# A change to a kernel

A Trainium2 kernel in raw Bass. Each change is traced through the code before it is run; then its result is given, and at the end why.

## The inputs

From the reference program:

~~~python
D_MODEL = 1024
BATCH = 1
SEQ = 512
DEPTH = 2
GRID_W = 64
CHUNK = 128
EPS = 1e-6
MIX_WIDTH = D_MODEL
RET_HEADS = 8
RET_DH = (MIX_WIDTH // 2) // RET_HEADS
RET_WIDTH = RET_HEADS * RET_DH
ROPE_BASE = 10000.0
NA_HEADS = 8
NA_DH = (MIX_WIDTH // 2) // NA_HEADS
NA_WIDTH = NA_HEADS * NA_DH
NA_WIN_R = 8
NA_WIN_C = 16
NA_QBLK = 16
AB_IN_DIM = 4 * RET_WIDTH + 3 * NA_WIDTH
SSD_INNER = 2 * D_MODEL
SSD_HEADDIM = 64
SSD_HEADS = SSD_INNER // SSD_HEADDIM
SSD_GROUPS = 4
SSD_HPG = SSD_HEADS // SSD_GROUPS
SSD_STATE = 128
SSD_CONV = 5
SSD_XBC = SSD_INNER + 2 * SSD_GROUPS * SSD_STATE
SSD_IN_DIM = SSD_INNER + SSD_XBC + 2 * SSD_HEADS
FFN_DIM = 2816
FFN_CONV = 3
N_EVEN = (DEPTH + 1) // 2
N_ODD = DEPTH // 2
CHUNK_2 = 64
N_MIXERS = 4
N_A = len(range(0, DEPTH, N_MIXERS))
N_B = len(range(1, DEPTH, N_MIXERS))
N_C = len(range(2, DEPTH, N_MIXERS))
N_D = len(range(3, DEPTH, N_MIXERS))
Q_BLOCK = 128
MLA_HEADS = 16
MLA_NOPE = 64
MLA_ROPE = 32
MLA_V = 64
def setup_inputs(seed=0):
    out = dict(first_inputs(seed))
    for name, value in second_inputs(seed + 1).items():
        if name != "x":
            out[name + "_2"] = value
    return out
def setup_inputs(seed=0):
    import zlib
    import numpy as np
    out = dict(_drawn_inputs(seed))
    spreads = {}
    factors = {'c_conv_b': 2.952,
     'norm_mix_2': 6.07,
     'norm_ffn_2': 3.682,
     'mla_q_norm_2': 8.0,
     'mla_kv_norm_2': 8.0,
     'mla_q_gain_2': 8.0,
     'mla_k_gain_2': 8.0,
     'mlstm_head_norm_2': 8.0}
    for name, (base, spread) in spreads.items():
        noise = np.random.default_rng([zlib.crc32(name.encode()), seed]).standard_normal(out[name].shape)
        drawn = base * np.exp(spread * noise) if base else spread * noise
        out[name] = __import__('jax').numpy.asarray(drawn.astype(out[name].dtype))
    for name, factor in factors.items():
        out[name] = (out[name] * factor).astype(out[name].dtype)
    return out
~~~

## The kernel

This version passes the check below. Parts that the changes do not touch are left out, as marked.

~~~python
import math
from contextlib import ExitStack
import numpy as np
import concourse.bass as bass
from concourse import mybir
F32 = mybir.dt.float32
F32R = mybir.dt.float32r
ALU = mybir.AluOpType
ACT = mybir.ActivationFunctionType
AX = mybir.AxisListType
P = 128
SEQ = 512
# ... lines 13 to 17 left out
BLOCK = 8 * P
# ... lines 19 to 21 left out
ROWS = SEQ // GRID_W
# ... lines 23 to 26 left out
MLA_HEADS, MLA_QK, MLA_NOPE, MLA_ROPE = 16, 96, 64, 32
Q_RANK, KV_RANK = 384, 256
# ... lines 29 to 58 left out
TABLES = {"base": [("ident", P), ("ones", P)],
          "ab": [("blk64", P), ("centre", P), ("cos", SEQ), ("sin", SEQ), ("dist", WIDE - 1), ("namask", 3 * 256)],
          "step": [("stepF", WIDE), ("stepB", WIDE)],
          "mla": [("mmask", SEQ), ("mcos", SEQ), ("msin", SEQ), ("half", P)]}
TABLE_WORDS = {k: sum(n for _, n in v) for k, v in TABLES.items()}
RPB_READ = 48 * 15
def shape_tables():
# ... lines 66 to 68 left out
    def angles(half, base_row, rows):
        inv = (f(1.0) / (f(10000.0) ** (np.arange(half, dtype=f) / f(half)))).astype(f)
# ... lines 71 to 73 left out
        for r in range(rows):
            c[base_row + r], s[base_row + r] = cos[r % half], sin[r % half]
# ... lines 76 to 89 left out
    t = {"ident": np.eye(P), "ones": np.ones((P, P)),
# ... lines 91 to 95 left out
         "half": p // HD == np.arange(P)[None, :] // HD}
    return {k: np.concatenate([t[n].astype(f) for n, _ in v], 1) for k, v in TABLES.items()}
class At:
    def __init__(self, base, r=None, step=4):
        self.base, self.r, self.step = base, r, step
    def __add__(self, k):
        return At(self.base + k, self.r, self.step)
    def half(self):
# ... lines 104 to 109 left out
def tiles(eng, lo, hi, group=4):
    trips = (hi - lo) // group
    if trips >= 2:
        with eng.Fori(0, trips) as r:
# ... lines 114 to 118 left out
def build(nc, A, stop=None):
    with ExitStack() as ctx:
        sems = {}
        def sem(name):
            if name not in sems:
                sems[name] = ctx.enter_context(nc.semaphore(name))
            return sems[name]
# ... lines 126 to 158 left out
        bank = [ctx.enter_context(nc.psum_tensor(f"bank{i}", [P, SEQ], F32)) for i in range(8)]
        def tile(m, lo=0, hi=P):
# ... lines 161 to 191 left out
        def const(v, lo=0, hi=P):
            i = CONSTS[v]
            return stats[lo:hi, i:i + 1]
        def ordered(name):
            steps = [0]
            def step(eng, instruction):
                steps[0] += 1
                instruction.then_inc(sem(name), 1)
                eng.wait_ge(sem(name), steps[0])
# ... lines 201 to 208 left out
                .then_inc(sem(f"w_loaded{slot}"), 16)
        def sp_stream(sp):
            sp_load(sp, At(2))
            sp_load(sp, At(3))
            rows, query = FIRST["c_in"] + 17, FIRST["mla_q"]
            for i in map(At, range(4, 32)):
                sp.wait_ge(sem("w_used"), i.value(1, -3))
                sp_load(sp, i)
                if i.base >= 22 and i.base < 30:
                    sp_rotary(sp, i.base - 22)
            sp_shift(sp)
            for lo, hi in ((32, rows), (rows, Z0 + 5), (Z0 + 5, Z0 + 18), (Z0 + 18, query + 4), (query + 4, query + 9),
                           (query + 9, first_pair(0) + 2)):
                if lo == rows:
                    sp.wait_ge(sem("rows_stored"), 16)
# ... lines 224 to 237 stand in the diff
                sp_pairs(sp, f)
                rest = FIRST[f"mlp_down{f}"] + 4
                for i in tiles(sp, rest, NBLOCKS if f else first_pair(1) + 2):
                    sp.wait_ge(sem("w_used"), i.value(1, extra(rest) - 3))
                    sp_load(sp, i)
        def sp_rotary(sp, n):
            sp.wait_ge(sem("ab_read"), 8)
            if n >= 2:
                sp.wait_ge(sem("rot_done"), n - 1)
            out, src = rot_swap(n), tile(ROTARY[n])
            for lo in range(0, P, 32):
                a = lo + 32 if lo // 32 % 2 == 0 else lo - 32
                sp.dma_start(out[lo:lo + 32, :], src[a:a + 32, :]).then_inc(sem(f"moved{n % 2}"), 16)
        def sp_shift(sp):
            sp.wait_ge(sem("v_turned"), 4)
            for lo, x in ((0, 0), (HD, 1)):
                sp.dma_start(vs_na[lo:lo + HD, 0:6 * SEQ].rearrange("p (t x s) -> p t x s", t=3, x=2)[:, :, 1, :],
# ... lines 255 to 275 stand in the diff
                ssd_load(sp, 5)
            ssd_load(sp, 2 * j + 6)
            ssd_load(sp, 2 * j + 7)
        def act_split(act, i):
            if i.base >= NBLOCKS:
                return
            slot = i.base % 4
            act.wait_ge(sem(f"w_loaded{slot}"), i.quarter().value(16, 16))
            act.activation(whi[:, slot * BLOCK:(slot + 1) * BLOCK], wraw[:, slot * BLOCK:(slot + 1) * BLOCK],
                           ACT.Copy).then_inc(sem("w_hi"), 1)
        def act_split_quarter(act, i, q):
            at = i % 4 * BLOCK + q * 2 * P
            act.wait_ge(sem(f"w_loaded{i % 4}"), i // 4 * 16 + 16)
            ins = act.activation(whi[:, at:at + 2 * P], wraw[:, at:at + 2 * P], ACT.Copy)
            if q == 3:
# ... lines 291 to 304 left out
        def act_first_half(act):
            half = BLOCK // 2
            act.wait_ge(sem("w_loaded0"), 16)
            act.activation(whi[:, 0:half], wraw[:, 0:half], ACT.Copy).then_inc(sem("first_half"), 1)
            act.activation(whi[:, half:BLOCK], wraw[:, half:BLOCK], ACT.Copy).then_inc(sem("w_hi"), 1)
        def dve_first_half(dve):
            half = BLOCK // 2
            dve.wait_ge(sem("first_half"), 1)
            dve.tensor_tensor(wlo[:, 0:half], wraw[:, 0:half], whi[:, 0:half], ALU.subtract).then_inc(sem("first_half"), 1)
            dve.wait_ge(sem("w_hi"), 1)
            dve.tensor_tensor(wlo[:, half:BLOCK], wraw[:, half:BLOCK], whi[:, half:BLOCK], ALU.subtract)\
# ... lines 316 to 354 left out
        def act_rsqrt(act, src, dst, scale, eps, done, lo=0, hi=P, power=-0.5):
            act_order(act, act.activation(dst, src, ACT.Ln, bias=const(eps, lo, hi), scale=scale))
            act.activation(dst, dst, ACT.Exp, scale=power).then_inc(sem(done), 1)
        X_PIECES = (0, 2, 4)
        def act_norm(act, n):
            g, g0 = NORM_G[n]
            for m in range(KT):
                if n == 0:
                    if m == 0:
                        act.wait_ge(sem("moved0"), 32)
                    elif m in X_PIECES:
                        act.wait_ge(sem(f"moved{X_PIECES.index(m)}"), 16)
# ... lines 367 to 454 left out
        def dve_scaled(dve, name, m, norm, out, done, scale=None, view=None, hi=P):
# ... lines 456 to 458 left out
            src, by = bank[m.base % 4][0:hi, :], rstd[0:hi, :]
            if view:
                src, by = src.rearrange(view, r=ROWS), by.rearrange(view, r=ROWS)
            if scale is None:
                dve.tensor_tensor(out, src, by, ALU.mult).then_inc(sem(done), 1)
            else:
                dve.scalar_tensor_tensor(out=out, in0=src, scalar=scale, in1=by, op0=ALU.mult, op1=ALU.mult)\
# ... lines 466 to 545 left out
        def dve_columns(dve, src, n):
            dve.wait_ge(sem("column_turned"), n)
            dve_order(dve, dve.tensor_copy(stats[:, 4:4 + NT], src))
# ... lines 549 to 556 left out
        def wait_up(eng, name, m):
            eng.wait_ge(sem("w_used"), m.value(1, FIRST[name] + 1 + extra(FIRST[name])))
        def act_high(act, name, k):
            src, ready, _ = MIXERS[name]
# ... lines 561 to 564 left out
            act.activation(ahi[:, c:c + SEQ], src(k), ACT.Copy).then_inc(sem("a_hi"), 1)
# ... lines 566 to 644 left out
        def wait_down(eng, name, K, d, m):
            if m < KT - 1:
                eng.wait_ge(sem("down_done"), 7 * d + m + 1)
            else:
                eng.wait_ge(sem("w_used"), FIRST[name] + K + extra(FIRST[name]))
# ... lines 650 to 753 left out
        def act_ffn_up(act, f):
            b0 = FIRST[f"up{f}"]
            for lo, hi in ((0, 4), (4, 40), (40, 44)):
                for m in tiles(act, lo, hi):
# ... lines 758 to 763 left out
                    if m.base >= 4:
                        act.wait_ge(sem("ffn_hidden"), m.half().value(1, 22 * f - 1))
# ... lines 766 to 770 left out
        def dve_ffn_up(dve, f):
            b0 = FIRST[f"up{f}"]
            for lo, hi in ((0, 4), (4, 40), (40, 44)):
                for m in tiles(dve, lo, hi):
# ... lines 775 to 792 left out
                    if m.base % 2 == 1:
                        p = m.half()
# ... lines 795 to 821 left out
        SUM_AT = {"s1": 0, "s2": 1, "s3": 2, "s4": 3}
# ... lines 823 to 837 left out
        HALF_N = SEQ // 2
# ... lines 839 to 847 left out
        def wait_block(eng, f, n, second):
            i = first_pair(f) + 2 * n + second
            eng.wait_ge(sem(f"w_loaded{i % 4}"), i // 4 * 16 + 16)
        def quarter_hi(f, q, n):
            freed, half = {"a11": (4, 0), "s1": (4, 1), "a12": (5, 0), "s2": (5, 1), "s3": (2, 0), "s4": (2, 1),
                           "a22": (3, n % 2)}[q]
            a = (FIRST[f"mlp_up{f}"] + freed) % 4 * BLOCK + half * QUARTER
            return whi[:, a:a + QUARTER]
        def quarter_low(q, n):
            if q == "a22" and n % 2:
                return odd_lo[:, :]
            a = ("a11", "s1", "a12", "s2", "s3", "s4", "a22").index(q) * QUARTER
            return quarter_lo[:, a:a + QUARTER]
        def pair_bank(n, c):
            return bank[3 * (n % 2) + "xwz".index(c)][:, 0:HALF_N]
        def pair_tile(n, second, half):
            return tile(PLAIN + 2 * n + second)[:, half * HALF_N:(half + 1) * HALF_N]
# ... lines 865 to 885 left out
        def act_mlp_up(act, f):
# ... lines 887 to 897 left out
            def high(q, n):
# ... lines 899 to 902 left out
                if q in SUM_AT:
                    act.wait_ge(sem("sum_dve"), summed(f, q, n))
                    src = sum_raw(q)
                else:
                    wait_block(act, f, n, q == "a22")
                    src = block_raw(f, n, q)
                act.activation(quarter_hi(f, q, n), src, ACT.Copy).then_inc(sem("w_hi"), 1)
# ... lines 910 to 995 left out
        def dve_mlp_up(dve, f):
            name, norm = f"mlp_up{f}", 5 + 2 * f
            g, g0 = NORM_G[norm]
            def tokens(t):
                half = slice(0, HALF_N) if t == "t4" else slice(HALF_N, SEQ)
# ... lines 1001 to 1007 left out
                for j in range(4):
                    less = over_a[:, j * SEQ + HALF_N:(j + 1) * SEQ] if t == "t3" else mT[:, token("t1" if t == "t2" else "t2", j)]
                    ins = dve.scalar_tensor_tensor(out=mT[:, token(t, j)], in0=xt(4 + j)[:, half], scalar=col(g, g0 + 4 + j),
                                                   in1=less, op0=ALU.mult, op1=ALU.subtract)
                ins.then_inc(sem("sum_dve"), 1)
            def token_lows(t):
                dve.wait_ge(sem("sum_copied"), COPIES * f + 1 + TOKEN_SUMS.index(t) + 1)
# ... lines 1015 to 1033 left out
            def low(q, n):
                dve.wait_ge(sem("w_hi"), split(f, q, n))
                src = sum_raw(q) if q in SUM_AT else block_raw(f, n, q)
                dve.tensor_tensor(quarter_low(q, n), src, quarter_hi(f, q, n), ALU.subtract).then_inc(sem("w_lo"), 1)
# ... lines 1038 to 1103 left out
        def pe_mlp_up(pe, f, norm):
            pe_up(pe, f"mlp_up{f}", norm, [(2, 4, None, 0), (4, PLAIN, "mlp_relu", 32 * f - 3)])
            def product(q, n, c, start=False):
# ... lines 1107 to 1111 left out
                for j in range(4):
                    if t:
                        ah, al = tok_hi[:, token(t, j)], tok_lo[:, token(t, j)]
                    else:
                        half = slice(HALF_N, SEQ) if q == "s4" else slice(0, HALF_N)
                        ah, al = (a[:, half] for a in hn_parts(j if q == "a11" else 4 + j))
# ... lines 1118 to 1177 left out
        def pe_scores(pe, n0, items, n, before):
            before(pe, n)
            it = items[n]
            if it["max_before"]:
                pe.wait_ge(sem("item_max"), n0 + it["max_before"])
            if it["head_before"]:
                pe.wait_ge(sem("head_max"), n0 + it["head_before"])
            for e in range(2):
                if e == 1 and it["turned_before"]:
                    pe.wait_ge(sem("item_turned"), n0 + it["turned_before"])
# ... lines 1188 to 1192 left out
        def pe_softmax(pe, n0, items, soft, turned, turn_banks, first, before, hook, begun, part=None, turn_ahead=False):
            N = len(items)
            lo, hi = part or (0, N + 3)
            def turn(n):
                w = items[n]["w"]
                first(pe, n)
                if n >= 2:
                    pe.wait_ge(sem("item_turned"), n0 + n - 1)
                for e in range(2):
                    pe.wait_ge(sem("item_normed"), 2 * (n0 + n) + e + 1)
# ... lines 1203 to 1205 left out
                mm.then_inc(sem("item_transposed"), 1)
            def values(n):
                it = items[n]
                w = it["w"]
                pe.wait_ge(sem("item_turned"), n0 + n + 1)
                it["free"](pe)
                for c in range(w // P):
                    for e in range(2):
                        a = e * w + c * P
                        mm = pe.matmul(it["out"][e], it["v"][e][c], turned(n)[:, a:a + P], start=c == 0, stop=c == w // P - 1)
                mm.then_inc(sem("item_valued"), 1)
            for n in range(lo, hi):
                if begun <= n < N:
                    pe_scores(pe, n0, items, n, before)
# ... lines 1220 to 1222 left out
                hook(pe, n, "values")
                if n >= 3:
                    values(n - 3)
# ... lines 1226 to 1229 left out
        def act_softmax(act, n0, items, soft, turned, turn_banks, hook, part=None):
            N = len(items)
            lo, hi = part or (0, N + 3)
            for n in range(lo, hi):
                if 0 <= n - 2 < N:
                    m = n - 2
                    w = items[m]["w"]
                    act.wait_ge(sem("item_transposed"), n0 + m + 1)
                    if m >= 2:
                        act.wait_ge(sem("item_valued"), n0 + m - 1)
# ... lines 1240 to 1244 left out
                    ins.then_inc(sem("item_turned"), 1)
                if n < N:
                    w = items[n]["w"]
                    act.wait_ge(sem("item_max"), n0 + n + 1)
# ... lines 1249 to 1252 left out
        def dve_softmax(dve, n0, items, soft, ready, hook, part=None):
            N = len(items)
            lo, hi = part or (0, N + 1)
            for n in range(lo, hi):
                if n < N:
# ... lines 1258 to 1260 left out
                    if n >= 3:
                        dve.wait_ge(sem("item_transposed"), n0 + n - 2)
                    for e in range(2):
                        dve.wait_ge(sem("item_scored"), 2 * (n0 + n) + (2 if it["shared"] else e + 1))
# ... lines 1265 to 1271 left out
                    dve.wait_ge(sem("head_max"), n0 + n + 1)
                    if it["minus"] is None:
                        dve.tensor_scalar(stat(0, n, 0, 2), stat(2, n, 0, 2), -1.0, None, ALU.mult).then_inc(sem("item_max"), 1)
                    else:
                        dve.tensor_tensor(stat(0, n, 0, 2), stat(2, n, 0, 2), it["minus"], ALU.mult).then_inc(sem("item_max"), 1)
                if n >= 1:
                    m = n - 1
                    w = items[m]["w"]
                    dve.wait_ge(sem("item_exp"), 2 * (n0 + m) + 2)
# ... lines 1281 to 1378 left out
        ROTARY = (0, 4, 1, 5, 2, 6, 3, 7)
        def rot_swap(n):
            return sq[:, 0:SEQ] if n == 7 else mT[:, (2 + n % 2) * SEQ:(3 + n % 2) * SEQ]
        def dve_rotary(dve, n, parts=(0, 1, 2)):
# ... lines 1383 to 1386 left out
            if 0 in parts:
                dve.wait_ge(sem(f"moved{n % 2}"), (32, 16)[n % 2] + 64 * (n // 2 + 1))
# ... lines 1389 to 1460 left out
        def dve_retention(dve):
            for s in range(16):
# ... lines 1463 to 1474 left out
                if s in (6, 7, 10):
                    dve_rotary(dve, 7, ((6, 7, 10).index(s),))
# ... lines 1477 to 1532 left out
        def na_item(n):
            j, b = divmod(n, 4)
            chunks = [SHIFT.index(KEY0[b]), SHIFT.index(KEY0[b] + P)]
# ... lines 1536 to 1542 left out
        NA_ITEMS = [na_item(n) for n in range(16)]
# ... lines 1544 to 1621 left out
        def ab_ready(eng, k):
            if k.base < 4:
                eng.wait_ge(sem("gn_done"), k.base + 1)
            else:
                eng.wait_ge(sem("na_out"), k.base - 3)
        def ab_src(k):
            return tile(RV + k.base) if k.base < 4 else tile(NV + k.base - 4)
        def ab_free(pe, m):
            if m == 4:
                pe.wait_ge(sem("gn_rstd"), 4)
            if m == 0:
                pe.wait_ge(sem("item_max"), 15)
            if m in (1, 5):
                pe.wait_ge(sem("item_max"), 16)
            if m == 2:
                pe.wait_ge(sem("item_turned"), 16)
# ... lines 1638 to 1690 left out
        def c_tiles(eng, lo, hi):
            return map(At, range(lo, hi)) if lo == 1 else tiles(eng, lo, hi)
# ... lines 1693 to 1811 left out
        def ssd_load(eng, h):
            s = A["cs"]
            src = bass.AP(tensor=s.tensor, offset=s.offset + h * SEQ, ap=[[0, P], [32 * SEQ, 2], [1, SEQ]])
            dst = ssd_row(h, 0, 2).rearrange("p (d s) -> p d s", d=2)
            eng.dma_start(dst, src).then_inc(sem(f"decay_loaded{h % 6}"), 16)
# ... lines 1817 to 1878 left out
        def pe_ssd(pe):
# ... lines 1880 to 1909 left out
            for q in range(2 * SSD_HEADS):
                value(q)
                if q in Z_STEPS:
                    i = Z_STEPS.index(q)
# ... lines 1914 to 1985 left out
        def dve_ssd(dve):
# ... lines 1987 to 1997 left out
            for q in range(64):
# ... lines 1999 to 2005 left out
                if q - 2 in Z_STEPS and Z_STEPS.index(q - 2) % 2 == 1:
                    dve_z(dve, 2 + Z_STEPS.index(q - 2) // 2)
# ... lines 2008 to 2016 left out
        def ssd_ready(eng, k):
            eng.wait_ge(sem("ssd_out"), k.value(1, 1))
# ... lines 2019 to 2033 left out
            a = (26 + n % 6 * 2 + e) * SEQ
            return arena[:, a:a + SEQ]
        def mla_stat(kind, n, e, count=1):
            c = (4, 12, 20, 24)[kind] + n % (4, 4, 2, 2)[kind] * 2 + e
            return stats[:, c:c + count]
        def q_plain(j, lo=0, hi=P):
            return tile(j, lo, hi)
        def q_turned_rope(g, lo=0, hi=P):
            return tile(8 + g, lo, hi)
        def k_plain(j, lo=0, hi=P):
            return tile(12 + j, lo, hi)
        def k_rope(g, lo=0, hi=P):
            return tile(20 + g, lo, hi)
        def mla_turned(n):
# ... lines 2048 to 2054 stand in the diff
            return over_a[lo:hi, 2 * SEQ:3 * SEQ]
        def mla_sin(i):
            return over_a[:, (3 - i % 2 * 2) * SEQ:(4 - i % 2 * 2) * SEQ]
        def mla_rq(j):
            return sq[:, 0:SEQ] if j % 2 == 0 else rstd[:, :]
        def hn_tile(i):
            return over_hn[:, i * SEQ:(i + 1) * SEQ]
        def q_rope(g):
            return hn_tile(5 + g)
        def rope_squares(g, x):
            return hn_tile((9, 13)[g % 2] + x)
        def pair_squares(s):
            return hn_tile(s % 3)
        q_scale, q_minus = (over_hn[:, 15 * SEQ + i * 64:15 * SEQ + (i + 1) * 64] for i in range(2))
        RMS = [(0, 3, "qn", Q_RANK), (3, 5, "kvn", KV_RANK)]
# ... lines 2070 to 2134 left out
        def dve_rope_key(dve, stage):
            raw = tile(37)
            if stage == 0:
                dve.wait_ge(sem("mla_raw"), 6)
                dve.scalar_tensor_tensor(out=krope_sq(), in0=raw, scalar=0.5, in1=raw, op0=ALU.mult, op1=ALU.mult).then_inc(sem("krope"), 1)
                dve.tensor_scalar(krope(), raw, col("kgr"), None, ALU.mult).then_inc(sem("krope"), 1)
            else:
                dve_rotate(dve, krope(), 1, "krope")
                dve.wait_ge(sem("krope"), 3)
                dve.tensor_tensor(krope(), krope(), mla_sin(1), ALU.add).then_inc(sem("krope"), 1)
        def dve_rotate(dve, x, i, done):
            dve.wait_ge(*mla_moved(i))
            dve.tensor_tensor(mla_sin(i), mla_sin(i), mla["msin"], ALU.mult).then_inc(sem(done), 1)
            dve_order(dve, dve.tensor_tensor(x, x, mla["mcos"], ALU.mult))
        def pe_mla_up(pe):
            pe_up(pe, "mla_d", 4, [(2, 4, None, 0), (4, 6, "mla_raw", -3)])
        UNITS = [(kind, i if kind == "rope" else 2 * i + x) for i in range(4) for x, kind in ((0, "rope"), (0, "q"), (1, "q"))]
        UNITS += [(kind, j) for j in range(8) for kind in ("k", "v")]
        PROJ = [(FIRST["mla_q"] + u // 2, u % 2 * 3 * P, 3, 0) for u in range(12)]
        PROJ += [(FIRST["mla_kv"] + j // 4 * 2 + x, j % 4 * (2 * P, 0)[x], 2, 3) for j in range(8) for x in range(2)]
        LAST = [all(later[0] != PROJ[i][0] for later in PROJ[i + 1:]) for i in range(len(PROJ))]
# ... lines 2156 to 2161 stand in the diff
            if LAST[i]:
                eng.wait_ge(sem("w_used"), PROJ[i][0] + 1)
            else:
                eng.wait_ge(sem("proj_done"), i + 1 - sum(LAST[:i]))
        def pe_mla_proj(pe):
            def wait_read(i):
                kind, j = UNITS[i]
                if kind == "rope":
                    pe.wait_ge(sem("rope_read"), 3 * j + 3)
                elif kind == "q":
                    pe.wait_ge(sem("pair_read"), j + 1)
                elif kind == "k":
                    pe.wait_ge(sem("key_read"), j + 1)
                else:
                    pe.wait_ge(sem("proj_read"), j + 1)
            def project(i):
# ... lines 2178 to 2185 left out
                for k in range(kt):
                    if UNITS[i][0] == "v":
                        t = UNITS[i][1] % NT * P
# ... lines 2189 to 2193 left out
            def query_sums(p):
# ... lines 2195 to 2198 left out
                for b in range(NT):
                    c = 2 * (4 * p + b)
                    mm = pe.matmul(bank[1][:, c:c + 2], pair_squares(p)[:, b * P:(b + 1) * P],
                                   wide(mla["half"][:, 0:1], [HD, 2]), start=True, stop=True)
                mm.then_inc(sem("head_sum"), 1)
            def key_sums(j):
                pe.wait_ge(sem("pair_sq"), 8 + j + 1)
                if j == 0:
                    pe.wait_ge(sem("mla_rstd"), 2)
                else:
                    pe.wait_ge(sem("head_rsqrt"), j)
                pe.matmul(bank[6][:, :], mla["half"], pair_squares(8 + j), start=True, stop=True)\
                    .then_inc(sem("head_sum"), 1)
            for i in range(len(UNITS) + 2):
                if i < len(UNITS):
# ... lines 2214 to 2227 stand in the diff
                    act.wait_ge(sem("head_sum"), s - 2)
                act.activation(pair_squares(s), src[:, :], ACT.Square).then_inc(sem("pair_read"), 1)
            def read(i):
                kind, j = UNITS[i]
                wait_proj(act, i)
                src = bank[UNIT_BANK[i]]
                if kind == "rope":
                    act.activation(q_rope(j), src[:, :], ACT.Copy, scale=col("qgr")).then_inc(sem("rope_read"), 1)
                    for x, mask in enumerate(("even32", "odd32")):
                        if j >= 2:
                            act.wait_ge(sem("pair_sq"), 2 * (j - 2) + x + 1)
                        act.activation(rope_squares(j, x), src[:, :], ACT.Square, scale=col(mask)).then_inc(sem("rope_read"), 1)
                elif kind == "q":
                    act.activation(q_plain(j), src[:, :], ACT.Copy, scale=col("qgn"))
                    square_pair(j, src)
                elif kind == "k":
                    square_pair(8 + j, src)
                else:
                    a = j % NT * DM + j // NT * SEQ
                    act.activation(vs_mla[:, a:a + SEQ], src[:, :], ACT.Copy).then_inc(sem("proj_read"), 1)
            def key_root(j):
                act.wait_ge(sem("head_sum"), 8 + j + 1)
                if j >= 2:
                    act.wait_ge(sem("head_normed"), j - 1)
                act_rsqrt(act, bank[6][:, :], mla_rq(j), 1.0 / MLA_QK, EPS, "head_rsqrt")
            for i in range(len(UNITS) + 2):
                if i == 27:
                    act_mla_soft(act, (2, 4))
                if i < len(UNITS):
                    read(i)
                if i in MLA_SPLITS:
                    act_split(act, mla_split(i))
                if i == 3:
                    act_latent_root(act, 1)
                if i == 6:
                    act_latent_high(act, 1)
                if i == 13:
                    act.wait_ge(sem("head_sum"), 8)
# ... lines 2266 to 2276 stand in the diff
                    pool.wait_ge(sem("rope_read"), s // 2 * 3 + 2 + s % 2)
                else:
                    pool.wait_ge(sem("krope"), 1)
                other = rope_squares(s // 2, s % 2) if s < 8 else krope_sq()
                pool.tensor_tensor(pair_squares(s), pair_squares(s), other, ALU.add).then_inc(sem("pair_sq"), 1)
        def dve_key(dve, j, parts=("plain", "rope")):
            by = mla_rq(j)
            if "plain" in parts:
                dve.wait_ge(sem("head_rsqrt"), j + 1)
                dve.scalar_tensor_tensor(out=k_plain(j), in0=bank[UNIT_BANK[12 + 2 * j]][:, :], scalar=col("kgn"), in1=by,
                                         op0=ALU.mult, op1=ALU.mult).then_inc(sem("key_read"), 1)
            if "rope" in parts:
                for e in range(2):
                    lo = j % 2 * MLA_ROPE + e * HD
                    ins = dve.tensor_tensor(k_rope(j // 2, lo, lo + MLA_ROPE), krope(lo, lo + MLA_ROPE), by[lo:lo + MLA_ROPE, :],
                                            ALU.mult)
                ins.then_inc(sem("head_normed"), 1)
        def dve_mla_proj(dve):
            def rope(g):
                i = g + (g > 0)
                if g == 0:
                    dve.wait_ge(sem("tables_loaded"), 48)
                dve_rotate(dve, q_rope(g), i, "q_sin")
                dve.wait_ge(sem("q_sin"), g + 1)
                dve.tensor_tensor(q_turned_rope(g), q_rope(g), mla_sin(i), ALU.add).then_inc(sem("q_built"), 1)
            for i in range(len(UNITS) + 2):
                if i in MLA_SPLITS:
# ... lines 2304 to 2313 stand in the diff
                    dve.wait_ge(sem("krope"), 4)
                if i == 26:
                    dve_mla_soft(dve, (0, 1))
# ... lines 2317 to 2323 stand in the diff
        def mla_item(n):
            j, b, e2 = n // 8 * 2 + n % 2, mla_block(n), n % 2 * 2
            w, heads_, m = (b + 1) * P, (2 * j, 2 * j + 1), 4 * j + b
            return {"w": w, "score": [bank[e2 + e][:, 0:w] for e in range(2)], "shared": False,
                    "bias": [mla["mmask"][:, SEQ - w:SEQ]] * 2,
                    "scale": [q_scale[:, 2 * m + e:2 * m + e + 1] for e in range(2)], "minus": q_minus[:, 2 * m:2 * m + 2],
                    "v": [[vs_mla[:, t * DM + h * HD:t * DM + (h + 1) * HD] for t in range(b + 1)] for h in heads_],
                    "out": [bank[4 + j % 2][rows(e)[0]:rows(e)[1], b * P:(b + 1) * P] for e in range(2)]}
        MLA_ITEMS = [mla_item(n) for n in range(32)]
        def mla_collect(act, j):
            act.wait_ge(sem("item_valued"), len(NA_ITEMS) + j // 2 * 8 + 7 + j % 2)
            act.activation(over_hn[:, j * SEQ:(j + 1) * SEQ], bank[4 + j % 2][:, :], ACT.Copy).then_inc(sem("mla_out"), 1)
        def pe_mla_step(pe, s):
            n0 = len(NA_ITEMS)
            def scores(s):
                g, b = s // 4, mla_block(2 * s)
                w, c = (b + 1) * P, b * P
                if s == 0:
                    pe.wait_ge(sem("pair_read"), 8)
                    pe.wait_ge(sem("q_built"), 4)
                    pe.wait_ge(sem("q_scaled"), 2)
                    pe.wait_ge(sem("proj_read"), 7)
                    pe.wait_ge(sem("head_normed"), 5)
                pe.wait_ge(sem("head_normed"), 2 * g + 2)
# ... lines 2348 to 2353 stand in the diff
                                  k_plain(2 * g + x, lo, hi)[:, 0:w], start=True, stop=False)
                for x in range(2):
                    for e in range(2):
                        lo = x * MLA_ROPE + e * HD
                        pe.matmul(bank[2 * x + e][:, 0:w], q_turned_rope(g, lo, lo + MLA_ROPE)[:, c:c + P],
                                  k_rope(g, lo, lo + MLA_ROPE)[:, 0:w], start=False, stop=True).then_inc(sem("item_scored"), 1)
            def turn(n):
                w = MLA_ITEMS[n]["w"]
# ... lines 2362 to 2367 stand in the diff
                    pe.wait_ge(sem("item_turned"), n0 + n - 1 + both)
                for e in range(2):
                    pe.wait_ge(sem("item_normed"), 2 * (n0 + n) + e + 1)
                    out, at = turn_at(mla_turn_banks, n, e, w)
                    for c in range(0, w, P):
                        mm = pe.transpose(out[:, at + c:at + c + P], mla_soft(n, e)[:, c:c + P], ident)
                mm.then_inc(sem("item_transposed"), 1)
            def values(n):
                it, j = MLA_ITEMS[n], n // 8 * 2 + n % 2
                w = it["w"]
                pe.wait_ge(sem("item_turned"), n0 + n + 1)
                if n < 2:
                    pe.wait_ge(sem("proj_read"), 4)
                    pe.wait_ge(sem("key_read"), 7 + n)
                elif n % 8 < 2:
                    pe.wait_ge(sem("mla_out"), j - 1)
                for c in range(w // P):
                    for e in range(2):
                        a = e * w + c * P
                        mm = pe.matmul(it["out"][e], it["v"][e][c], mla_turned(n)[:, a:a + P], start=c == 0, stop=c == w // P - 1)
                mm.then_inc(sem("item_valued"), 1)
            if 2 <= s <= 17:
                turn(2 * s - 4)
            if s < 16:
                scores(s)
            for j, lo, hi in {16: ((0, 0, 2),), 17: ((0, 2, 4),), 18: ((1, 2, 4),)}.get(s, ()):
# ... lines 2394 to 2400 stand in the diff
            if 2 <= s <= 17:
                values(2 * s - 4)
        def act_mla_soft(act, part):
            n0 = len(NA_ITEMS)
            def copy(m):
                w = MLA_ITEMS[m]["w"]
                act.wait_ge(sem("item_transposed"), n0 + m + 1)
                if m >= 2 and m % 2 == 0:
                    act.wait_ge(sem("item_valued"), n0 + m - 1)
                if m >= 4 and m % 2 == 1:
                    act.wait_ge(sem("item_valued"), n0 + m - 3)
                if 2 * w <= SEQ:
                    ins = act.activation(mla_turned(m)[:, 0:2 * w], bank[mla_turn_banks(m)[0]][:, 0:2 * w], ACT.Copy)
                else:
                    for e in range(2):
                        ins = act.activation(mla_turned(m)[:, e * w:e * w + w], bank[mla_turn_banks(m)[e]][:, 0:w], ACT.Copy)
                ins.then_inc(sem("item_turned"), 1)
            def exponentials(m):
                w = MLA_ITEMS[m]["w"]
                act.wait_ge(sem("item_max"), n0 + m + 1)
                for e in range(2):
                    act.activation(mla_soft(m, e)[:, 0:w], mla_soft(m, e)[:, 0:w], ACT.Exp, bias=mla_stat(0, m, e),
                                   scale=MLA_ITEMS[m]["scale"][e], accum_out=mla_stat(1, m, e)).then_inc(sem("item_exp"), 1)
            for n in range(*part):
                if 4 <= n < 36:
                    copy(n - 4)
                if 2 <= n < 34:
                    exponentials(n - 2)
                if n >= 12 and n % 8 in (4, 5):
                    mla_collect(act, (n - 12) // 8 * 2 + n % 2)
                if 8 <= n < 12:
                    act_split_quarter(act, FIRST["mla_o"] + 1, n - 8)
                if n in (20, 24):
                    act_high(act, "mla_o", At(n // 4 - 5))
        def dve_mla_soft(dve, part):
            n0 = len(NA_ITEMS)
            def maxima(n):
                it = MLA_ITEMS[n]
                w = it["w"]
                if n == 0:
                    dve.wait_ge(sem("q_scaled"), 2)
                if n >= 6:
                    dve.wait_ge(sem("item_transposed"), n0 + n - 5)
                for e in range(2):
                    dve.wait_ge(sem("item_scored"), 2 * (n0 + n) + e + 1)
                    ins = dve.tensor_tensor_reduce(out=mla_soft(n, e)[:, 0:w], in0=it["score"][e], in1=it["bias"][e], scale=1.0,
                                                   scalar=NEG, op0=ALU.add, op1=ALU.max, accum_out=mla_stat(2, n, e))
                    if e == 0:
                        ins.then_inc(sem("head_max"), 1)
                    else:
                        dve_order(dve, ins)
                dve.wait_ge(sem("head_max"), n0 + n + 1)
                dve.tensor_tensor(mla_stat(0, n, 0, 2), mla_stat(2, n, 0, 2), it["minus"], ALU.mult).then_inc(sem("item_max"), 1)
            def normed(m):
                w = MLA_ITEMS[m]["w"]
                dve.wait_ge(sem("item_exp"), 2 * (n0 + m) + 2)
                dve_order(dve, dve.reciprocal(mla_stat(3, m, 0, 2), mla_stat(1, m, 0, 2)))
                for e in range(2):
                    dve.tensor_scalar(mla_soft(m, e)[:, 0:w], mla_soft(m, e)[:, 0:w], mla_stat(3, m, e), None, ALU.mult)\
                        .then_inc(sem("item_normed"), 1)
            for s in range(*part):
                if s >= 1:
                    normed(2 * s - 2)
                if s < 16:
                    maxima(2 * s)
                    maxima(2 * s + 1)
                if s >= 1:
                    normed(2 * s - 1)
                if 6 <= s < 8:
                    for q in range(2):
                        dve_split_quarter(dve, FIRST["mla_o"] + 1, 2 * s - 12 + q)
                if s in (7, 8):
                    dve_key(dve, s - 1, ("rope",))
                if s in (12, 14):
                    dve_low_part(dve, "mla_o", At(s // 2 - 6))
        def pe_mla(pe):
            pe_mla_proj(pe)
            for s in range(2, 19):
# ... lines 2479 to 2488 stand in the diff
            return over_hn[:, k.base * SEQ:(k.base + 1) * SEQ]
# ... lines 2490 to 2495 stand in the diff
            if m == 6:
                pe.wait_ge(sem("item_turned"), n0 + 32)
            if m == 5:
                pe.wait_ge(sem("mla_out"), 8)
        CAP = 15.001
        vs_ml = mT
        bc_ml = arena[:, 32 * SEQ:36 * SEQ]
        ml_g, ml_f, ml_c = (tile(24 + i, 0, NGATE) for i in range(3))
        ml_tmp = [tile(27 + i, 0, NGATE) for i in range(5)]
        ml_small = over_a[:, 3 * SEQ:4 * SEQ]
        g_s, f_s, c_s, w_s = (ml_small[:, i * 144:(i + 1) * 144] if i < 3 else ml_small[:, 432:448] for i in range(4))
        def ml_exp(n):
            return tile(24 + n % 2)
        def ml_clamped(n):
            return tile(31)[:, (n % 2) * P:(n % 2 + 1) * P]
# ... lines 2511 to 2536 left out
        def dve_ml_up(dve):
# ... lines 2538 to 2541 left out
            for m in map(At, range(1, ML_O)):
# ... lines 2543 to 2548 left out
                if m.base in (12, 16):
                    half = m.base // 4 - 3
                    dve_tokens(dve, "ml_in", 9 + 4 * half, lambda t: vs_ml[:, t * DM + half * SEQ:t * DM + (half + 1) * SEQ],
                               3 + 3 * half, "ml_read")
# ... lines 2553 to 2564 left out
        def pe_ml_gates(pe, stage):
            if stage == 0:
                pe.wait_ge(sem("sp_done"), 3)
                for i, src in enumerate((ml_g, ml_f)):
                    for t in range(NT):
                        mm = pe.transpose(bank[4 + i][:, t * NGATE:(t + 1) * NGATE], src[:, t * P:(t + 1) * P],
# ... lines 2571 to 2815 left out
        def ml_ready(eng, k):
            eng.wait_ge(sem("ml_out"), k.value(1, 1))
# ... lines 2818 to 2830 left out
        def hidden(kind, base):
            def ready(eng, k):
                eng.wait_ge(sem(kind), k.value(1, base + 1))
# ... lines 2834 to 2844 left out
        MIXERS = {"ab_out": (ab_src, ab_ready, ab_free), "c_out": (ssd_src, ssd_ready, ssd_free),
# ... lines 2846 to 2878 left out
        def _(sp):
            def load_x(i):
                lo, hi = (X_PIECES + (KT,))[i:i + 2]
                sp.dma_start(xT[:, lo * SEQ:hi * SEQ].rearrange("p (k s) -> p k s", k=hi - lo),
                             A["x"][lo * P:hi * P].rearrange("(k p) s -> p k s", p=P)).then_inc(sem(f"moved{i}"), 16)
# ... lines 2884 to 3009 left out
def lay_out(inp):
# ... lines 3011 to 3038 left out
    values = ukv[:, :, 1].reshape(2, P, 2, SEQ).transpose(2, 1, 0, 3)
# ... lines 3040 to 3043 left out
    query = np.concatenate([uq[:, hs, lo:hi].reshape(Q_RANK, P) for g in range(0, MLA_HEADS, 4) for hs, lo, hi in
# ... lines 3045 to 3052 left out
    stream = [ab_in, down(a("ab_w_out")[0]), up(a("ffn_w_up")[0], pairs), down(a("ffn_w_down")[0]),
              up(padded(c_in, 0, 41 * P), [40] + [16 + i for i in conv] + list(range(16))), down(a("c_w_out")[0]), up(a("ffn_w_up")[1], pairs), down(a("ffn_w_down")[1]),
              up(a("mla_w_dq_2")[0]), up(dkv[:, :KV_RANK]), up(key_rope),
              heads(query, 3, 2, P, 12), np.stack([part[i].reshape(P, BLOCK) for i in range(2) for part in (keys, values)]),
# ... lines 3057 to 3103 left out
~~~

## The check

Each version is built for the chip and then run in the instruction-level simulator with its race detector on. The run must end, and the outputs must be finite and agree with the reference within bounds. A version can fail by a data race, a semaphore race, a deadlock, NaN or inf, wrong values, a read of memory that it has not written, or a refusal by the build. The simulator fills memory that was never written with NaN and refuses most reads of bytes that still belong to an earlier tile. The race detector takes semaphore waits and drains, with what follows from them, as order. Queue order serves between TensorE's matmuls and transposes, except in the row-tile case below; on another engine it does not order a compute instruction's write after an earlier compute instruction's read, whatever the distance. It also counts as data races, when nothing orders them, two engines on one PSUM bank and 32-partition quadrant, reads included; two matmuls from different row tiles of one tiling mode into one bank and quadrant; and two Pool instructions in which different Q7 cores both read or both write the same 16 partitions, the cores being counted from each operand's start partition. A wait on an engine's compute instruction covers its earlier compute instructions. Most reads of SBUF or PSUM bytes last written under another tensor's name are refused, padding included.

## Change 1, to the kernel above

~~~diff
--- before.py
+++ after.py
@@ -224,14 +224,11 @@
                     sp.wait_ge(sem("dt_rows"), 3)
                     for h in range(5):
                         ssd_load(sp, h)
-                if lo == query + 4:
-                    sp_mla_rotary(sp, 0)
-                    sp_mla_rotary(sp, 1)
                 for i in tiles(sp, lo, hi) if lo not in (Z0 + 5, query + 4) else map(At, range(lo, hi)):
                     sp.wait_ge(sem("w_used"), i.value(1, -3))
                     sp_load(sp, i)
-                    if lo == query + 4 and i.base - lo in (1, 2, 4):
-                        sp_mla_rotary(sp, {1: 2, 2: 3, 4: 4}[i.base - lo])
+                    if lo == query + 4 and i.base - lo < 4:
+                        mla_rotary_moves(sp, (0, 2, 3, 4)[i.base - lo])
                     if lo == Z0 + 5:
                         sp_rows(sp, i.base - lo)
             for f in range(2):
@@ -255,21 +252,23 @@
                              vs_na[HD - lo:P - lo, x * SEQ:(6 + x) * SEQ].rearrange("p (t x s) -> p t x s", t=3, x=2)[:, :, x, :])\
                     .then_inc(sem("v_shifted"), 16)
         def mla_moved(i):
-            return sem(f"moved{i % 2}"), (288, 272)[i % 2] + 128 * (i // 2 + 1)
-        def sp_mla_rotary(sp, i):
             if i == 1:
-                sp.wait_ge(sem("krope"), 2)
+                return sem("moved_key"), 128
+            return sem(f"moved{i % 2}"), (288, 272)[i % 2] + 128 * (i // 2 + 1 - i % 2)
+        def mla_rotary_moves(eng, i):
+            if i == 1:
+                eng.wait_ge(sem("krope"), 2)
             else:
-                sp.wait_ge(sem("rope_read"), 3 * (i - (i > 0)) + 1)
+                eng.wait_ge(sem("rope_read"), 3 * (i - (i > 0)) + 1)
             if i == 3:
-                sp.wait_ge(sem("krope"), 4)
+                eng.wait_ge(sem("krope"), 4)
             elif i >= 2:
-                sp.wait_ge(sem("q_built"), i // 2)
+                eng.wait_ge(sem("q_built"), i // 2)
             src = krope() if i == 1 else q_rope(i - (i > 0))
             half = MLA_ROPE // 2
             for lo in range(0, P, half):
                 a = lo + half if lo // half % 2 == 0 else lo - half
-                sp.dma_start(mla_sin(i)[lo:lo + half, :], src[a:a + half, :]).then_inc(mla_moved(i)[0], 16)
+                eng.dma_start(mla_sin(i)[lo:lo + half, :], src[a:a + half, :]).then_inc(mla_moved(i)[0], 16)
         def sp_rows(sp, j):
             sp.wait_ge(sem("ssd_exp"), 4 * (j + 1))
             if j == 0:
@@ -2048,7 +2047,7 @@
             a = 24 * SEQ if n % 4 == 3 else MLA_T["mmask"] + TABLE_WORDS["mla"] + n % 2 * 1024
             return arena[:, a:a + 1024]
         def mla_turn_banks(n):
-            return (7, 6) if n % 2 == 0 else (6, 7)
+            return (7, 6) if n in (0, 1, 3) or n >= 4 and n % 2 == 0 else (6, 7)
         def krope_sq():
             return over_a[:, 0:SEQ]
         def krope(lo=0, hi=P):
@@ -2156,6 +2155,7 @@
         UNIT_BANK = [(0, 2, 3)[u % 3] for u in range(12)] + [(2, 7)[j // 7] if kind == "v" else (7, 3, 4, 5, 3, 7, 4, 5)[j] for kind, j in UNITS[12:]]
         MLA_EARLY = {26: 0, 28: 1}
         MLA_SPLITS = [0, 2, 4, 6, 8, 10, 12, 16, 22]
+        MLA_ROPES = [5, 8, 11, 14]
         def mla_split(i):
             return At(FIRST["mla_q"] + MLA_SPLITS.index(i) + 2)
         def wait_proj(eng, i):
@@ -2214,14 +2214,16 @@
                     project(i)
                 if i == 2:
                     pe_latent_sums(pe, 1)
+                if i in MLA_EARLY and MLA_EARLY[i] == 1:
+                    pe_mla_step(pe, 1)
                 if i >= 2:
                     kind, j = UNITS[i - 2]
                     if kind == "q":
                         query_sums(j)
                     if kind == "k":
                         key_sums(j)
-                if i in MLA_EARLY:
-                    pe_mla_step(pe, MLA_EARLY[i])
+                if i in MLA_EARLY and MLA_EARLY[i] == 0:
+                    pe_mla_step(pe, 0)
         def act_mla_proj(act):
             def square_pair(s, src):
                 if s >= 3:
@@ -2266,11 +2268,12 @@
                     act_rsqrt(act, bank[1][:, 0:64], q_scale, 1.0, MLA_QK * EPS, "q_scaled")
                     act.wait_ge(sem("q_scaled"), 1)
                     act.activation(q_minus, q_scale, ACT.Copy, scale=-1.0).then_inc(sem("q_scaled"), 1)
-                if i == len(UNITS):
-                    key_root(7)
                 if i >= 2 and UNITS[i - 2] in [("k", j) for j in range(7)]:
                     key_root(UNITS[i - 2][1])
+            act_mla_soft(act, (4, 5))
+            key_root(7)
         def pool_mla(pool):
+            mla_rotary_moves(pool, 1)
             for s in range(16):
                 pool.wait_ge(sem("pair_read"), s + 1)
                 if s < 8:
@@ -2304,10 +2307,10 @@
                     dve_split(dve, mla_split(i))
                 if i == 4:
                     dve_latent_norm(dve, 1)
-                if 2 <= i < len(UNITS) and UNITS[i - 2][0] == "rope":
-                    rope(UNITS[i - 2][1])
-                if i == 2:
+                if i == 3:
                     dve_rope_key(dve, 1)
+                if i in MLA_ROPES:
+                    rope(MLA_ROPES.index(i))
                 if i == 7:
                     dve_latent_low(dve, 1)
                 if i == 12:
@@ -2317,7 +2320,7 @@
                 if 2 <= i < 28 and UNITS[i - 2][0] == "k":
                     j = UNITS[i - 2][1]
                     dve_key(dve, j, ("plain", "rope") if j < 6 else ("plain",))
-            dve_mla_soft(dve, (1, 2))
+            dve_mla_soft(dve, (1, 3))
             dve_key(dve, 7, ("plain",))
         def mla_block(n):
             return (n // 2 + (n > 7)) % 4
@@ -2348,6 +2351,8 @@
                 for x in range(2):
                     if s:
                         pe.wait_ge(sem("item_max"), n0 + 2 * s - 1 + x)
+                    if x == 1 and s >= 3:
+                        values(2 * s - 5)
                     for e in range(2):
                         lo, hi = rows(e)
                         pe.matmul(bank[2 * x + e][:, 0:w], q_plain(2 * g + x, lo, hi)[:, c:c + P],
@@ -2362,6 +2367,8 @@
                 if n == 0:
                     pe.wait_ge(sem("proj_read"), 8)
                 if n == 1:
+                    pe.wait_ge(sem("item_turned"), n0 + 1)
+                if n == 2:
                     pe.wait_ge(sem("head_rsqrt"), 8)
                 both = n and max(w, MLA_ITEMS[n - 1]["w"]) > SEQ // 2
                 if n >= 2 or both:
@@ -2394,7 +2401,7 @@
                 pe_row(pe, "mla_o", j, lo, hi)
             if 2 <= s <= 17:
                 turn(2 * s - 3)
-            if s >= 3:
+            if s >= 16:
                 values(2 * s - 5)
             if s == 17:
                 pe_row(pe, "mla_o", 1, 0, 2)
@@ -2479,10 +2486,10 @@
                 pe_mla_step(pe, s)
         def act_mla(act):
             act_mla_proj(act)
-            act_mla_soft(act, (4, 38))
+            act_mla_soft(act, (5, 38))
         def dve_mla(dve):
             dve_mla_proj(dve)
-            dve_mla_soft(dve, (2, 17))
+            dve_mla_soft(dve, (3, 17))
         def mla_ready(eng, k):
             eng.wait_ge(sem("mla_out"), k.value(1, 1))
         def mla_src(k):
@@ -2490,6 +2497,8 @@
         def mla_banks(pe, m):
             n0 = len(NA_ITEMS)
             if m == 0:
+                pe.wait_ge(sem("item_max"), n0 + 31)
+            if m == 2:
                 pe.wait_ge(sem("item_max"), n0 + 32)
             if m == 4:
                 pe.wait_ge(sem("mla_out"), 7)
~~~

### Trace

1. The diff, hunk by hunk.
- SP stream: moves 0 and 1 before the `query + 4` loop go; moves 0, 2, 3, 4 follow loads `query+4` to `query+7`.
- `mla_moved` and `mla_rotary_moves`: move 1 (key) gets semaphore `moved_key`; move 3 on `moved1` gets a lower count.
- `mla_turn_banks`: items 0, 1, 3 use (7, 6), item 2 uses (6, 7).
- `MLA_ROPES = [5, 8, 11, 14]` is new.
- PE projection: step 1 precedes `key_sums(7)`.
- ACT: `act_mla_soft(act, (4, 5))` precedes `key_root(7)`, and the later range starts at 5.
- Pool: issues move 1 first.
- DVE: `dve_rope_key(dve, 1)` at i = 3, `rope(g)` at 5, 8, 11, 14; soft range (1, 3) precedes `dve_key(7)`, then (3, 17).
- PE scores: `values(2*s-5)` sits before the x = 1 matmuls; turn waits change; the tail keeps `values` for s >= 16.
- `mla_banks`: m = 0 waits `item_max` n0+31, m = 2 waits n0+32.

2. Move counts. Each call issues 8 DMAs of 16 partitions, 128 in all. i = 0 gives `moved0` 288+128 = 416, i = 2 gives 544, i = 4 gives 672. i = 3 gives `moved1` 272 + 128*(1+1-1) = 400, since move 1 has left that semaphore. i = 1 gives `moved_key` 128, alone on its name. The Trainium skill's DMA page says only the full increment means data landed; every wait is for a full count. Moves 2 and 4 wait `q_built` 1 and 2, so their increments cannot meet the earlier waits. Counts agree.

3. Buffers of the moves. `mla_sin(1)` and `mla_sin(3)` are `over_a` slot 1; 0, 2, 4 are slot 3. Move 3 waits `krope` 4, the add that reads slot 1. Move 2 waits `q_built` 1, move 4 waits `q_built` 2: both are the readers of slot 3. Move 1 on Pool waits `krope` 2, so its source `krope()` is written. These close.

4. Do SP and DVE lock? Load `query+4` needs block `query` used (units 0, 1); move 0 needs `rope_read` 1 (unit 0). DVE reaches `rope(0)` at i = 5 after splitting `query+4` at i = 4. Load `query+5` needs units 2, 3; move 2 needs `rope_read` 4 and `q_built` 1. Load `query+6` needs units 4, 5, and its split is at i = 8, after `rope(0)`. Move 3 needs `rope_read` 7 and `krope` 4 from i = 3; `rope(2)` waits for it at i = 11. Move 4 needs `rope_read` 10 and `q_built` 2 from i = 8; load `query+8` follows and is split at i = 12. `rope(3)` at 14 comes after. No cycle in the printed waits.

5. Turn banks. Widths: n = 0, 1 are 128; 2, 3 are 256; 4, 5 are 384. Items 0 and 1 both use bank 7; turn(1) waits `item_turned` n0+1, the copy of item 0. Item 2 uses bank 6 and waits `head_rsqrt` 8, the last read of bank 6 by `key_root(7)`. Item 3 uses bank 7 and waits `item_turned` n0+2, the copy of item 1. Item 4 takes both banks and `both` makes it n0+4. ACT calls the same function. Item 0's bank 7 held v7; `proj_read` 8 covers that. No bank conflict here.

6. The new order at the join. PE step 1 needs `item_max` n0+1 and n0+2, which DVE gives at i = 26. Then `key_sums(7)` needs `head_rsqrt` 7, `key_root(6)` at ACT's i = 26. ACT (4, 5): copy(0) needs turn(0), which needs normed(0) in DVE s = 1; exponentials(2) needs maxima(2), scored by step 1. Then `key_root(7)`, then n = 5. DVE s = 2: maxima 4, 5 need scores(2), which need `item_max` n0+4 from s = 1; normed(3) needs ACT's n = 5, whose copy(1) needs turn(1), which needs copy(0) and normed(1). After that, `dve_key(7)`. No cycle.

7. `values` in scores. At s = 3, values(1) needs `item_turned` n0+2 (ACT n = 5) and `key_read` 8 (after DVE s = 2): both come without scores(3). At s = 7, values(9) needs `mla_out` 2, which is collect(1) at ACT n = 13, behind turn(9) from s = 6 and values(7) from s = 6. At s = 15 it is values(25); s = 16 to 18 give 27, 29, 31. Every odd item occurs once, and the order 0, 1, 2, 3 is kept. Values write banks 4 and 5, away from the open score groups in banks 0 to 3.

8. `mla_banks`. Item 30 scores in banks 0 and 1, item 31 in 2 and 3. `item_max` n0+31 covers item 30, n0+32 covers item 31. The printed waits fit bank m for m = 4 and 6 as well; the body of `pe_row` is left out.

9. The DVE order at the front of the projection. The key rotation calls `dve_rotate(dve, krope(), 1, "krope")`, which reads `mla["msin"]` and then `mla["mcos"]`. Who orders those table bytes before the read? The printed wait is inside `rope`: `if g == 0: dve.wait_ge(sem("tables_loaded"), 48)`. Before the change, at i = 2, `rope(0)` ran first in the body and `dve_rope_key(dve, 1)` after it, so the wait stood ahead of both. Now `if i == 3: dve_rope_key(dve, 1)` runs, and `rope(0)` with its wait runs at i = 5.

10. Is the table covered by another wait DVE has made by i = 3? Its printed waits are: `mla_raw` 6 in stage 0; those in the splits at i = 0 and 2; and `moved_key` 128. `moved_key` comes from Pool DMAs behind `krope` 2, DVE's own increment. The splits follow `w_loaded` and `w_hi`; weight loads are other DMAs. The skill's DMA page says DMAs are not ordered by queue or engine, only by the completion semaphore, and a weight load's completion does not cover the table. PE's first use of `mla["half"]`, in `query_sums(0)`, comes at its i = 3, so a wait there would not reach DVE through the earlier splits.

11. The table load itself and the earlier DVE code are left out, so an indirect order cannot be excluded. The load may well have landed long before i = 3, so values could be right; the race detector, however, asks for an order, and the printed one is gone.

12. Weighing. Counts, banks, step order and the tail hold. The one fault found is the DVE read of `msin` and `mcos` at i = 3 against the DMA that writes the mla table, with its wait left behind at i = 5. It is independent of timing, unless an omitted wait covers it. The forecast is a data race on the mla table.

Verdict before the run: it fails with a data race (chance of passing: 27 in 100).

### Result

The version passed the check.

## Why change 1 passed

A near version failed with a data race:

~~~text
PsumBankConflict: PSUM bank conflict (core 0): Activation READ(bank7) and the earlier PE WRITE(bank7) both use PSUM bank 7, partitions 0-31, and nothing orders them: the earlier instruction is PE instruction #6363 and engine Activation is only synchronized with PE instructions through #6357.
Prior Instruction I-14611 :  PE Matmult out=[dt.float32@bank7_set+384:[[512, 128], [1, 128]]] in=[dt.float32@base_t_61_set:[[256, 128], [1, 128]], dt.float32@arena_63_set+16000:[[24094, 128], [1, 128]]] start_tensor_calc=True stop_tensor_calc=True is_transpose=True tile_size=(128, 128) tile_position=(0, 0)  update:S[item_transposed]++1
[cut]
~~~

From that version to this one:

~~~diff
--- before.py
+++ after.py
@@ -2048,5 +2048,5 @@
             return arena[:, a:a + 1024]
         def mla_turn_banks(n):
-            return (7, 6) if n % 2 == 0 or n == 1 else (6, 7)
+            return (7, 6) if n in (0, 1, 3) or n >= 4 and n % 2 == 0 else (6, 7)
         def krope_sq():
             return over_a[:, 0:SEQ]
@@ -2369,5 +2369,5 @@
                 if n == 1:
                     pe.wait_ge(sem("item_turned"), n0 + 1)
-                if n == 3:
+                if n == 2:
                     pe.wait_ge(sem("head_rsqrt"), 8)
                 both = n and max(w, MLA_ITEMS[n - 1]["w"]) > SEQ // 2
~~~

The tight place is the reuse of bank 7 across the first transposed items. `turn(2)` waits `item_turned` for n0+n-1+both. With both widths at most 256, `both` is 0, so the wait is n0+1: the copy of item 0 only.

In the near version items 0, 1 and 2 all had bank 7, so `turn(2)` could write there while ACT had still to copy item 1. The message shows a PE transpose at `bank7_set+384` with `update:S[item_transposed]++1`, and an unordered ACT read of bank 7. Likely that is item 2's last transpose (e = 1, w = 256, c = 128: 256+128 = 384) against the copy of item 1. #6357 to #6363 also fits two matmuls of `values(0)` and four transposes.

Now `n in (0, 1, 3) or n >= 4 and n % 2 == 0` puts item 2 in bank 6 and item 3 in bank 7, where `turn(3)` waits n0+2, the copy of item 1. Bank 6 was last read by `key_root`, so the wait on `head_rsqrt` 8 moved to `if n == 2:`.

The deciding rule, from the task's check and the PSUM skill page: two engines on one bank and quadrant need an order.

On a chip. No chip run of this version is shown, and a pass in the simulator leaves that open.

The trace in hindsight. Step 9 started the wrong finding and step 12 ranked it first. It quoted `if i == 3:` with `dve_rope_key(dve, 1)` and the later `if g == 0: dve.wait_ge(sem("tables_loaded"), 48)`. Its observation is right: before the change `rope(0)` ran first at i = 2. The error was to forecast a race because that wait had moved. The run shows the accesses are ordered; no printed line shows by what.

Step 10 listed DVE's waits but dismissed the splits by the weight loads and PE's first `mla["half"]`. A split also waits `w_hi`, which carries whatever ACT had already waited for; that was not weighed. Step 11 said an indirect order could not be excluded, and step 12 still forecast a race: the open question should have stayed open.

Step 5 had the real risk right, with the correct waits n0+1 for `turn(1)`, `head_rsqrt` 8 for item 2 and n0+2 for item 3. The counts in steps 2, 6 and 7 recheck.

To carry over. When a change reassigns PSUM banks to pipelined items, check for each item that its wait covers the copy of the last earlier item in that same bank, and that a bank's one-time wait moves to its new first user.
